# Causal masking of the diagonal score blocks in the attention inner loop (`scores`)

A Trainium2 kernel in Tile, reviewed for correctness before it was run.

## The reference

~~~python
import jax, jax.numpy as jnp
from jax import lax
import numpy as np
D_MODEL = 1024
BATCH = 1
SEQ = 2048
DEPTH = 2
EPS = 1e-6
D_LRU = 384
LRU_HEADS = 6
LRU_HEAD_DIM = D_LRU // LRU_HEADS
CONV_WIDTH = 4
LRU_C = 8.0
MLA_HEADS = 6
QK_NOPE_DIM = 64
QK_ROPE_DIM = 32
V_HEAD_DIM = 64
D_MLA = MLA_HEADS * V_HEAD_DIM
Q_LORA_RANK = 384
KV_LORA_RANK = 256
ROPE_BASE = 10000.0
Q_BLOCK = 128
POOL_WINDOWS = (2, 4, 8, 16)
POOL_GROUP_DIM = 64
D_POOL = POOL_GROUP_DIM * len(POOL_WINDOWS)
D_MIX = D_LRU + D_MLA + D_POOL
IN_SIZES = (D_LRU, D_LRU, Q_LORA_RANK, KV_LORA_RANK, QK_ROPE_DIM, D_MLA, D_POOL, D_POOL)
D_IN = sum(IN_SIZES)
kernel_name = "hybrid_lru_mla_pool_trunk"
def rms_norm(x, g):
    xf = x.astype(jnp.float32)
    y = xf * lax.rsqrt(jnp.mean(xf * xf, axis=-1, keepdims=True) + EPS)
    return (y * g.astype(jnp.float32)).astype(x.dtype)
def rope_tables(seq_len):
    pos = jnp.arange(seq_len, dtype=jnp.float32)
    inv_freq = ROPE_BASE ** (-jnp.arange(0, QK_ROPE_DIM, 2, dtype=jnp.float32) / QK_ROPE_DIM)
    ang = pos[:, None] * inv_freq[None, :]
    return jnp.cos(ang), jnp.sin(ang)
def apply_rope(x, cos, sin):
    shape = (1, x.shape[1]) + (1,) * (x.ndim - 3) + (QK_ROPE_DIM // 2,)
    c = cos.reshape(shape)
    s = sin.reshape(shape)
    xf = x.astype(jnp.float32)
    x1, x2 = jnp.split(xf, 2, axis=-1)
    return jnp.concatenate([x1 * c - x2 * s, x1 * s + x2 * c], axis=-1).astype(x.dtype)
def causal_depthwise_conv(x, w, b):
    S = x.shape[1]
    xp = jnp.pad(x, ((0, 0), (CONV_WIDTH - 1, 0), (0, 0)))
    y = b
    for k in range(CONV_WIDTH):
        y = y + xp[:, k:k + S, :] * w[k]
    return y
def rg_lru(x, w_r, b_r, w_i, b_i, lam):
    B, S, _ = x.shape
    xf = x.astype(jnp.float32)
    xh = xf.reshape(B, S, LRU_HEADS, LRU_HEAD_DIM)
    r = jax.nn.sigmoid(jnp.einsum('bshi,hij->bshj', xh, w_r.astype(jnp.float32)).reshape(B, S, D_LRU) + b_r.astype(jnp.float32))
    i = jax.nn.sigmoid(jnp.einsum('bshi,hij->bshj', xh, w_i.astype(jnp.float32)).reshape(B, S, D_LRU) + b_i.astype(jnp.float32))
    log_a = -LRU_C * r * jax.nn.softplus(-lam.astype(jnp.float32))
    a = jnp.exp(log_a)
    u = jnp.sqrt(-jnp.expm1(2.0 * log_a)) * (i * xf)
    def combine(left, right):
        a_l, h_l = left
        a_r, h_r = right
        return a_l * a_r, a_r * h_l + h_r
    _, h = lax.associative_scan(combine, (a, u), axis=1)
    return h.astype(x.dtype)
def mla(c_q, c_kv, k_r, q_norm_g, w_uq, kv_norm_g, w_ukv, cos, sin):
    B, S, _ = c_q.shape
    q = (rms_norm(c_q, q_norm_g) @ w_uq).reshape(B, S, MLA_HEADS, QK_NOPE_DIM + QK_ROPE_DIM)
    q_nope = q[..., :QK_NOPE_DIM]
    q_rope = apply_rope(q[..., QK_NOPE_DIM:], cos, sin)
    kv = (rms_norm(c_kv, kv_norm_g) @ w_ukv).reshape(B, S, MLA_HEADS, QK_NOPE_DIM + V_HEAD_DIM)
    k_nope = kv[..., :QK_NOPE_DIM]
    v = kv[..., QK_NOPE_DIM:]
    k_rope = apply_rope(k_r, cos, sin)
    scale = (QK_NOPE_DIM + QK_ROPE_DIM) ** -0.5
    outs = []
    for blk in range(S // Q_BLOCK):
        q0 = blk * Q_BLOCK
        q1 = q0 + Q_BLOCK
        s = (jnp.einsum('bqhd,bkhd->bhqk', q_nope[:, q0:q1], k_nope[:, :q1])
             + jnp.einsum('bqhr,bkr->bhqk', q_rope[:, q0:q1], k_rope[:, :q1]))
        s = s.astype(jnp.float32) * scale
        mask = jnp.arange(q1)[None, :] <= (q0 + jnp.arange(Q_BLOCK))[:, None]
        s = jnp.where(mask, s, -1e30)
        p = jax.nn.softmax(s, axis=-1).astype(v.dtype)
        outs.append(jnp.einsum('bhqk,bkhd->bqhd', p, v[:, :q1]))
    return jnp.concatenate(outs, axis=1).reshape(B, S, D_MLA)
def multi_scale_pool(x, w_pool, pool_scale):
    B, S, _ = x.shape
    xf = x.astype(jnp.float32)
    n_seen = jnp.arange(1, S + 1, dtype=jnp.float32)
    outs = []
    for g, w in enumerate(POOL_WINDOWS):
        xg = xf[..., g * POOL_GROUP_DIM:(g + 1) * POOL_GROUP_DIM]
        cs = jnp.cumsum(xg, axis=1)
        lower = jnp.pad(cs, ((0, 0), (w, 0), (0, 0)))[:, :S]
        cnt = jnp.minimum(n_seen, float(w))[None, :, None]
        outs.append((cs - lower) / cnt - xg)
    pooled = jnp.stack(outs, axis=2)
    y = jnp.einsum('bsgi,gij->bsgj', pooled, w_pool.astype(jnp.float32)).reshape(B, S, D_POOL)
    return (y * pool_scale.astype(jnp.float32)).astype(x.dtype)
def setup_inputs(seed: int = 0) -> dict:
    key = jax.random.key(seed)
    ks = jax.random.split(key, 20)
    def nrm(k, shape, scale):
        return scale * jax.random.normal(k, shape, jnp.float32)
    u = jax.random.uniform(ks[9], (DEPTH, D_LRU), jnp.float32, minval=0.9, maxval=0.999)
    s = u ** (1.0 / LRU_C)
    lru_lambda = jnp.log(s) - jnp.log1p(-s)
    return {
        "x": nrm(ks[0], (BATCH, SEQ, D_MODEL), 1.0),
        "norm_g": 1.0 + nrm(ks[1], (DEPTH, D_MODEL), 0.02),
        "w_in": nrm(ks[2], (DEPTH, D_MODEL, D_IN), D_MODEL ** -0.5),
        "conv_w": nrm(ks[3], (DEPTH, CONV_WIDTH, D_LRU), CONV_WIDTH ** -0.5),
        "conv_b": nrm(ks[4], (DEPTH, D_LRU), 0.01),
        "w_rg": nrm(ks[5], (DEPTH, LRU_HEADS, LRU_HEAD_DIM, LRU_HEAD_DIM), LRU_HEAD_DIM ** -0.5),
        "b_rg": nrm(ks[6], (DEPTH, D_LRU), 0.01),
        "w_ig": nrm(ks[7], (DEPTH, LRU_HEADS, LRU_HEAD_DIM, LRU_HEAD_DIM), LRU_HEAD_DIM ** -0.5),
        "b_ig": nrm(ks[8], (DEPTH, D_LRU), 0.01),
        "lru_lambda": lru_lambda,
        "q_norm_g": 1.0 + nrm(ks[10], (DEPTH, Q_LORA_RANK), 0.02),
        "w_uq": nrm(ks[11], (DEPTH, Q_LORA_RANK, MLA_HEADS * (QK_NOPE_DIM + QK_ROPE_DIM)), Q_LORA_RANK ** -0.5),
        "kv_norm_g": 1.0 + nrm(ks[12], (DEPTH, KV_LORA_RANK), 0.02),
        "w_ukv": nrm(ks[13], (DEPTH, KV_LORA_RANK, MLA_HEADS * (QK_NOPE_DIM + V_HEAD_DIM)), KV_LORA_RANK ** -0.5),
        "w_pool": nrm(ks[14], (DEPTH, len(POOL_WINDOWS), POOL_GROUP_DIM, POOL_GROUP_DIM), POOL_GROUP_DIM ** -0.5),
        "pool_scale": 1.0 + nrm(ks[15], (DEPTH, D_POOL), 0.1),
        "w_out": nrm(ks[16], (DEPTH, D_MIX, D_MODEL), D_MIX ** -0.5),
        "final_norm_g": 1.0 + nrm(ks[17], (D_MODEL,), 0.02),
    }
def reference(x, norm_g, w_in, conv_w, conv_b, w_rg, b_rg, w_ig, b_ig, lru_lambda,
              q_norm_g, w_uq, kv_norm_g, w_ukv, w_pool, pool_scale, w_out, final_norm_g):
    S = x.shape[1]
    cos, sin = rope_tables(S)
    offsets = np.cumsum(IN_SIZES)[:-1].tolist()
    for l in range(DEPTH):
        h = rms_norm(x, norm_g[l])
        z = h @ w_in[l]
        za, ga, cq, ckv, kr, gb, zc, gc = jnp.split(z, offsets, axis=-1)
        xa = causal_depthwise_conv(za, conv_w[l], conv_b[l])
        ya = rg_lru(xa, w_rg[l], b_rg[l], w_ig[l], b_ig[l], lru_lambda[l]) * jax.nn.silu(ga)
        yb = mla(cq, ckv, kr, q_norm_g[l], w_uq[l], kv_norm_g[l], w_ukv[l], cos, sin) * jax.nn.silu(gb)
        yc = multi_scale_pool(zc, w_pool[l], pool_scale[l]) * jax.nn.silu(gc)
        y = jnp.concatenate([ya, yb, yc], axis=-1)
        x = x + y @ w_out[l]
    return rms_norm(x, final_norm_g)
_drawn_inputs = setup_inputs
def setup_inputs(seed=0):
    import zlib
    import numpy as np
    out = dict(_drawn_inputs(seed))
    spreads = {}
    factors = {'norm_g': 3.911,
     'b_rg': 8.0,
     'b_ig': 8.0,
     'q_norm_g': 8.0,
     'kv_norm_g': 8.0,
     'final_norm_g': 2.876}
    for name, (base, spread) in spreads.items():
        noise = np.random.default_rng([zlib.crc32(name.encode()), seed]).standard_normal(out[name].shape)
        drawn = base * np.exp(spread * noise) if base else spread * noise
        out[name] = __import__('jax').numpy.asarray(drawn.astype(out[name].dtype))
    for name, factor in factors.items():
        out[name] = (out[name] * factor).astype(out[name].dtype)
    return out
~~~

## The kernel before

This version passed the check below.

Parts that the change does not touch are left out, as marked.

~~~python
import numpy as np
import concourse.bacc as bacc
import concourse.bass as bass
import concourse.tile as tile
from concourse import mybir
from concourse.bass_utils import run_bass_kernel_spmd
F32 = mybir.dt.float32
F32R = mybir.dt.float32r
F16 = mybir.dt.float16
BF16 = mybir.dt.bfloat16
I32 = mybir.dt.int32
AF = mybir.ActivationFunctionType
ALU = mybir.AluOpType
AX = mybir.AxisListType
PSUM = bass.MemoryType.PSUM
DRAM = bass.MemoryType.DRAM
L = 2
D = 1024
S = 2048
C = 512
NC = S // C
KD = D // 128
EPS = 1e-6
LN64 = float(np.log(64.0))
QK_SCALE = float(96.0 ** -0.5)
NZW = 6
LASTC = ((0, 256), (256, 512))
RATES = (6, 5, 5)
WARM = 34
PT = 4
YG = 4
NL = 17
HL = 1
QE = 2
MP = (2, 2, 2, 2)
UL = 3
FINE = 2
BANKS = {"mm": 3, "ax": 2, "sm": 1, "po": 1, "su": 1}
PAR = {}
NPAR = 0
for _n, _w in (("ng", 16), ("prm", 48), ("kg", 4), ("qg", 6), ("pscl", 4), ("fg", 8), ("rcnt", 34)):
    PAR[_n] = (NPAR, _w)
    NPAR += _w
RUNITS = [((p, c), (p, c + 1)) for p in range(3) for c in range(0, NC, 2)]
MAGIC = float(0x5F3759DF)
VH = 129
VW = 6 * VH
QB = 129
def body(nc, tc, a, ctx):
    pool = lambda name, side, **kw: tc.tile_pool(name=name, bufs=1, side=side, reuse_waits="tile", **kw)
    cst = ctx.enter_context(pool("cst", "left"))
    big = ctx.enter_context(pool("big", "left"))
    zwp = ctx.enter_context(pool("zwp", "left"))
    tp = ctx.enter_context(pool("tp", "left"))
    psum = ctx.enter_context(tc.tile_pool(name="psum", bufs=1, space=PSUM))
    dram = ctx.enter_context(tc.tile_pool(name="dram", bufs=1, space=DRAM))
    zwt = [zwp.tile([128, 8 * VW], F16, name=f"zw{i}") for i in range(2)]
    def T(name, dt=F32):
        return tp.tile([128, 512], dt, tag="t", bufs=7, name=name)
    def PS(tag, name):
        return psum.tile([128, 512], F32, tag=tag, bufs=BANKS[tag], name=name)
    def dbg(key, shape):
        if key in a:
            return a[key]
        return dram.tile(shape, F32, name=key)
    idb = cst.tile([128, 128], BF16, name="idb")
    mkk = cst.tile([128, 128], BF16, name="mkk")
    mkq = cst.tile([128, 512], BF16, name="mkq")
    on22 = cst.tile([128, 128], F32R, name="on22")
    ones = on22[:].bitcast(F32)
    idt = cst.tile([128, 128], F32, name="idt")
    junk = cst.tile([128, 512], BF16, name="junk")
    tiny = cst.tile([128, 2], F32, name="tiny")
    gp = cst.tile([128, L, 3, 4], F32, name="gp")
    par = cst.tile([128, NPAR], F32, name="par")
    gs = cst.tile([128, L, KD], F32, name="gs")
    hsc = cst.tile([128, L, 2], F32, name="hsc")
    hinv = cst.tile([128, L], F32, name="hinv")
    gsq = cst.tile([128, L], F32, name="gsq")
    def view(name, *shape):
        o, n = PAR[name]
        v = par[:, o : o + n]
        if len(shape) == 2:
            return v.rearrange("p (a b) -> p a b", a=shape[0])
        if len(shape) == 3:
            return v.rearrange("p (a b c) -> p a b c", a=shape[0], b=shape[1])
        return v
    ng, prm, kg, qg = view("ng", L, KD), view("prm", L, 3, 8), view("kg", L, 2), view("qg", L, 3)
    pscl, fg, rcnt = view("pscl", L, 2), view("fg", KD), view("rcnt", 2, 17)
    one = T("one")
    nc.vector.memset(one[:, 0:128], 1.0)
    nc.vector.tensor_copy(on22[:], one[:, 0:128])
    nc.vector.memset(tiny[:, 0:1], 1e-30)
    nc.vector.memset(tiny[:, 1:2], LN64)
    nc.vector.memset(mkq[:], 0.0)
    def masks():
        idf = T("idf")
        nc.sync.dma_start(idf[:, 0:384], a["masks"])
        nc.vector.tensor_copy(idb[:], idf[:, 0:128])
        nc.vector.tensor_copy(idt[:], idf[:, 0:128])
        nc.vector.tensor_copy(mkq[:, 384:512], idf[:, 128:256])
        nc.vector.tensor_copy(mkk[:], idf[:, 256:384])
    def gate_params(room):
        o, n = PAR["prm"]
        nc.sync.dma_start(room[:, 0:n], a["par"][:, o : o + n])
        pr = room[:, 0:n].rearrange("p (a b c) -> p a b c", a=L, b=3)
        nc.vector.tensor_scalar(gp[:, :, :, 0:2], pr[:, :, :, 5:7], 0.5, None, ALU.mult)
        lam = pr[:, :, :, 7:8]
        sp = room[:, n : n + 15 * L].rearrange("p (a b c) -> p a b c", a=L, b=3)
        e_, y_, q_, w_, m_ = (sp[:, :, :, i : i + 1] for i in range(5))
        nc.scalar.activation(w_, lam, AF.Abs)
        nc.scalar.activation(e_, w_, AF.Exp, scale=-1.0)
        nc.vector.tensor_scalar(q_, e_, 2.0, None, ALU.add)
        nc.vector.reciprocal(q_, q_)
        nc.vector.tensor_tensor(y_, e_, q_, ALU.mult)
        nc.vector.tensor_tensor(q_, y_, y_, ALU.mult)
        nc.vector.tensor_scalar(w_, q_, 1.0 / 19.0, 1.0 / 17.0, ALU.mult, ALU.add)
        for d in (15.0, 13.0, 11.0, 9.0, 7.0, 5.0, 3.0, 1.0):
            nc.vector.tensor_tensor(w_, w_, q_, ALU.mult)
            nc.vector.tensor_scalar(w_, w_, 1.0 / d, None, ALU.add)
        nc.vector.tensor_tensor(w_, w_, y_, ALU.mult)
        nc.vector.tensor_scalar(m_, lam, -1.0, 0.0, ALU.mult, ALU.max)
        nc.vector.tensor_scalar(w_, w_, 2.0, None, ALU.mult)
        nc.vector.tensor_tensor(m_, m_, w_, ALU.add)
        nc.vector.tensor_scalar(gp[:, :, :, 2:3], m_, -4.0, None, ALU.mult)
        nc.vector.tensor_scalar(gp[:, :, :, 3:4], m_, 2.0, None, ALU.mult)
    side = []
    clock = [0]
    def step(item):
        try:
            item[0] = clock[0] + max(1, next(item[1]))
        except StopIteration:
            side.remove(item)
    def spawn(gen):
        item = [clock[0], gen]
        side.append(item)
        step(item)
    def tick():
        clock[0] += 1
        for item in list(side):
            if item[0] <= clock[0]:
                step(item)
    fine = []
    def between():
        if fine and next(fine[0], None) is None:
            fine.pop(0)
    def pow2(ss, out):
        hb = tp.tile([128, 2], I32, tag="p2h", bufs=4, name="hb")
        o = out.bitcast(I32)
        if ss.shape[1] > 1:
            nc.vector.tensor_reduce(out[:, 0:1], ss, AX.X, ALU.add)
            ss = out[:, 0:1]
        nc.vector.tensor_scalar(o[:, 0:1], ss.bitcast(I32), 24, None, ALU.logical_shift_right)
        nc.vector.tensor_scalar(hb[:, 0:1], o[:, 0:1], -1.0, 203.0, ALU.mult, ALU.add)
        nc.vector.tensor_scalar(hb[:, 1:2], o[:, 0:1], 51.0, None, ALU.add)
        nc.vector.tensor_scalar(o, hb[:], 23, None, ALU.logical_shift_left)
    def gains():
        ps = PS("sm", "pp")
        for l in range(L):
            nc.scalar.activation(junk[:, 0:KD], ng[:, l, :], AF.Square, accum_out=gsq[:, l : l + 1])
        nc.tensor.matmul(ps[:, 0:L], ones, gsq[:], start=True, stop=True)
        for l in range(L):
            pow2(ps[:, l : l + 1], hsc[:, l, :])
            nc.vector.tensor_scalar(gs[:, l, :], ng[:, l, :], hsc[:, l, 0:1], 2.0 ** -4, ALU.mult, ALU.mult)
            nc.vector.tensor_scalar(hinv[:, l : l + 1], hsc[:, l, 1:2], 2.0 ** 4, None, ALU.mult)
    def small(name, n=2, dt=F32, bufs=4):
        return cst.tile([128, n], dt, tag=name, bufs=bufs, name=name)
    def prep(srcs, gains, outs, sc, tag="sm", done=None):
        raws = []
        ssq = tp.tile([128, 8], F32, tag="ssq", bufs=4, name="ssq")
        for src in srcs:
            kp, n = src.shape[1], src.shape[2]
            raw = T("raw")
            r = raw[:, 0 : kp * n].rearrange("p (k n) -> p k n", k=kp)
            nc.sync.dma_start(r, src)
            raws.append((raw, r, kp, n))
        yield 1
        for i, (raw, r, kp, n) in enumerate(raws):
            if gains is not None:
                nc.gpsimd.tensor_tensor(r, r, gains[i].unsqueeze(2).broadcast_to([128, kp, n]), ALU.mult)
            nc.scalar.activation(
                junk[:, 0 : kp * n], raw[:, 0 : kp * n], AF.Square, accum_out=ssq[:, i : i + 1]
# ... lines 183 to 185 left out
        n = len(raws)
        nc.tensor.matmul(ps[:, 0:n], ones, ssq[:, 0:n], start=True, stop=True)
        pow2(ps[:, 0:n], sc)
        for (raw, r, kp, n), (hi, lo) in zip(raws, outs):
            nc.scalar.activation(hi, r, AF.Copy, scale=sc[:, 0:1])
            nc.vector.scalar_tensor_tensor(lo, r, sc[:, 0:1], hi, ALU.mult, ALU.subtract)
        if done is not None:
            done()
    def halve(acc, hi, lo):
# ... lines 195 to 197 left out
    def colsum(ps, parts):
        for n, x in enumerate(parts):
            nc.tensor.matmul(ps, on22[:], x, start=n == 0, stop=n == 1)
    def rsqrt_compact(psrc, n, post):
        tr = T("tr")
        w = psrc.shape[1]
        nc.vector.transpose(tr[:, 0:w], psrc)
        v = tp.tile([128, w // 32], F32, tag="rv", bufs=3, name="rv")
        y = tp.tile([128, w // 32], F32, tag="ry", bufs=8, name="ry")
        t = tp.tile([128, w // 32], F32, tag="rt", bufs=3, name="rt")
# ... lines 208 to 227 left out
    krd = [dram.tile([NC, 32, 2, C], F16, name=f"kr{l}") for l in range(L)]
    wodr = [dram.tile([KD, 128, 2, KD, 128], F16, name=f"wo{l}") for l in range(L)]
    xdr = [dbg(f"x{l}", [KD, 128, S]) for l in range(L)]
    PASSES = ((0, 0), (0, 1), (1, 0))
    CS = [slice(c * C, (c + 1) * C) for c in range(NC)]
    swap = [(i + 16) % 32 for i in range(32)]
    def layer_start(l, rinv):
        zt = pool("zt", "right")
        st = {"l": l, "zw": {}, "zt": zt, "zp": zt.__enter__(), "x": a["xT"] if l == 0 else xdr[l - 1]}
        hab = [big.tile([128, 2, KD, S // 2], F16, tag=t, name="h" + t) for t in "AB"]
        st["h"] = lambda i, k, c: hab[c // 2][:, i, k, C * (c % 2) : C * (c % 2) + C]
        def LT(name, dt=F32):
            return st["zp"].tile([128, 528], dt, tag="l", bufs=NL, name=name)
        st["LT"] = LT
        def hstage(c, pace, room=None):
# ... lines 243 to 249 left out
            if l == 0:
                na = 1 if c else 2
                accs = [LT("acc")[:, 0:C] for _ in range(na)] if room is None else [room[-1]]
                for k in range(KD):
                    acc = accs[k % na]
                    if k < na:
                        sq = acc
                    elif room is not None:
                        sq = room[KD + k % 5]
                    else:
# ... lines 260 to 266 left out
                for n, acc in enumerate(accs):
                    nc.tensor.matmul(ps[:], ones, acc, start=n == 0, stop=n == na - 1)
                y = rsqrt_compact(ps[:], D, 1.0)
            else:
# ... lines 271 to 273 left out
            for k in range(KD):
                eng = nc.vector if k % 2 else nc.gpsimd
                eng.tensor_tensor(xs[k], xs[k], rb, ALU.mult)
                hi, lo, g = st["h"](0, k, c), st["h"](1, k, c), gs[:, l, k : k + 1]
# ... lines 278 to 283 left out
    ZSETS = ((0, 3, 15, 16, 17), (1, 4, 11, 13), (2, 5, 12, 14), (6, 7), (8, 9, 10))
    ZORDER = tuple(m for z in ZSETS for m in z)
    def zweight(st, m, tag="sm"):
# ... lines 287 to 291 left out
        def done():
            nc.vector.tensor_tensor(sc[:, 2:3], sc[:, 1:2], hinv[:, l : l + 1], ALU.mult)
            nc.vector.tensor_scalar(sc[:, 3:4], sc[:, 2:3], 0.5, None, ALU.mult)
        ks = (slice(0, 4), slice(4, 8))
        return prep(
            [a["win"][l, m, :, k, :] for k in ks],
            None,
            [(w[:, 0, k, :], w[:, 1, k, :]) for k in ks],
            sc[:, 0:2],
            done=done,
# ... lines 302 to 304 left out
    def zgroup(st, m, c):
# ... lines 306 to 309 left out
        for k in range(KD):
            for i, j in PASSES:
                nc.tensor.matmul(
                    ps[:], w[:, i, k, :], st["h"](j, k, c), start=n == 0, stop=n == 3 * KD - 1
                )
# ... lines 315 to 318 left out
    def layer(st):
        l = st["l"]
        last = l + 1 == L
        LT = st["LT"]
# ... lines 323 to 326 left out
        lsa = mq.tile([128, 11, 528], F32, tag="cqh", name="lsa")
        lsb = mp.tile([128, 7, 528], F32, tag="ckh", name="lsb")
        ssy = cst.tile([128, NC, KD], F32, tag="ssy", bufs=2, name="ssy")
# ... lines 330 to 346 left out
        def lru_weights():
            for j in range(3):
# ... lines 349 to 351 left out
                gw = mq.tile([128, 2, 2, 128], F32R, tag="wq", bufs=3, name="gw")
# ... lines 353 to 361 left out
        halo = cst.tile([128, 3, 4], F32, tag="halo", bufs=1, name="halo")
# ... lines 363 to 366 left out
        def lru_in(j, c, ps, sc):
# ... lines 368 to 379 left out
            for b in range(2):
                pg = PS("ax", "pg")
                for i in range(2):
                    nc.tensor.matmul(pg[:], gws[j][:, i, b, :], xs[b], start=i == 0, stop=i == 1)
                for g, t_ in ((0, tr), (1, ti)):
                    h, o = slice(64 * g, 64 * g + 64), slice(64 * b, 64 * b + 64)
# ... lines 386 to 406 left out
        H = 15
        def pool_weights(j):
# ... lines 409 to 413 left out
            prev = tp.tile([128, 16], F32, tag="phalo", bufs=2, name="prev")
# ... lines 415 to 417 left out
        def pool_in(j, c, ps, sc):
# ... lines 419 to 444 left out
            for n, (i, q) in enumerate(PASSES):
                nc.tensor.matmul(pg[:], pw[:, i, :], (xh, xl)[q][:, 0:C], start=n == 0, stop=n == 2)
            sg, yf, done = pg_[j, c]
            nc.vector.scalar_tensor_tensor(sg, sg, yf[:, 0:1], pg[:], ALU.mult, ALU.mult)
# ... lines 449 to 460 left out
        def latent(kind, i, c, ps, sc):
            n = 2 if kind == "k" else 3
            if kind not in hats:
                nm = "ckh" if kind == "k" else "cqh"
                hats[kind] = (mp if kind == "k" else mq).tile([128, 2, n, S], F16, tag=nm, name=nm)
# ... lines 466 to 492 left out
        wr = mp.tile([128, 2, KD, 32], F16, tag="wr", name="wr")
        krt = mp.tile([128, 2, 512], F16, tag="krt", name="krt")
        def krope():
            ps = PS("ax", "krp")
            n = 0
            for k in range(KD):
                for i, j in PASSES:
                    for c in range(NC):
                        nc.tensor.matmul(
                            ps[32 * c : 32 * c + 32, :],
                            wr[:, i, k, :],
# ... lines 504 to 514 left out
            nc.vector.stream_shuffle(ksw, kr, mask=swap)
            nc.gpsimd.tensor_tensor(kr, kr, ct, ALU.mult)
            nc.gpsimd.tensor_tensor(ksw, ksw, sn, ALU.mult)
            nc.vector.tensor_tensor(kr, kr, ksw, ALU.add)
            nc.scalar.activation(krt[:, 0, :], kr, AF.Copy)
            nc.vector.tensor_tensor(krt[:, 1, :], kr, krt[:, 0, :], ALU.subtract)
            nc.sync.dma_start(krd[l].rearrange("c r i x -> (c r) i x"), krt[:])
        wk = mp.tile([128, 2, 2, 384], F16, name="wk")
        wv = mp.tile([128, 2, 2, 384], F16, name="wv")
# ... lines 524 to 552 left out
        def query_weights():
            ks = (slice(0, 2), slice(2, 3))
            for _ in range(3):
                wq.append(mq.tile([128, 2, 3, 192], F16, tag="wq", bufs=3, name="wq"))
            yield from prep(
                [a["wuq"][l, p, :, k, :] for p in range(3) for k in ks],
                [qg[:, l, k] for p in range(3) for k in ks],
                [(wq[p][:, 0, k, :], wq[p][:, 1, k, :]) for p in range(3) for k in ks],
                qsc[:],
            )
# ... lines 563 to 575 left out
        def head_tiles(p, where, tag):
            t = where.tile([128, 2, 4, S], F16, tag=tag, name=f"kq{p}")
            kq.append(t)
            nc.gpsimd.memset(t[96:97, :, 0, :], 32768.0)
            for h in range(2):
                for i in range(2):
# ... lines 582 to 584 left out
        def split64(p, i, c, ps, scale):
            t = tp.tile([128, 2, 512], F16, tag="t", bufs=7, name="pq")
# ... lines 587 to 590 left out
        def keys(p, c, tag):
            ps = PS(tag, "kps")
            for n in range(6):
                k, (i, j) = n // 3, PASSES[n % 3]
                nc.tensor.matmul(
                    ps[:], wk[:, i, k, 128 * p : 128 * p + 128], hats["k"][:, j, k, CS[c]], start=n == 0, stop=n == 5
                )
            split64(p, 0, c, ps, sig[:, 2:3])
        vt = [t[:].rearrange("p (t h x) -> p t h x", t=8, h=6) for t in zwt]
        def values_of(t, tag):
            ps = PS(tag, "vps")
            for n in range(6):
                k, (i, j) = n // 3, PASSES[n % 3]
                nc.tensor.matmul(
                    ps[:, 0:384], hats["k"][:, j, k, 128 * t : 128 * t + 128], wv[:, i, k, :],
                    start=n == 0, stop=n == 5,
# ... lines 607 to 609 left out
            if t % 8 == 0:
                nc.gpsimd.memset(vt[t // 8][:, :, :, 128:129], 1.0)
            nc.scalar.activation(v[:, :, 64:128], p3, AF.Copy, scale=2.0 ** -11)
            nc.vector.scalar_tensor_tensor(
                v[:, :, 0:64], p3, 2.0 ** -11, v[:, :, 64:128], ALU.mult, ALU.subtract
            )
        def query(p, c, tag):
            ps = PS(tag, "qps")
            for n in range(9):
                k, (i, j) = n // 3, PASSES[n % 3]
                nc.tensor.matmul(
                    ps[:], wq[p][:, i, k, 0:128], hats["q"][:, j, k, CS[c]], start=n == 0, stop=n == 8
                )
            split64(p, 2, c, ps, 2.0 ** -13)
        def q_rope(x, tag):
            units = RUNITS[x]
            ps = PS(tag, "qrp")
            ct, sn, qs = T("ct"), T("sn"), T("qsw")
            nc.sync.dma_start(ct[:], a["rq"][x, 0])
            nc.sync.dma_start(sn[:], a["rq"][x, 1])
            for n in range(9):
                k, (i, j) = n // 3, PASSES[n % 3]
                for u, (p, c) in enumerate(units):
                    nc.tensor.matmul(
                        ps[64 * u : 64 * u + 64, :],
                        wq[p][:, i, k, 128:192],
# ... lines 636 to 639 left out
                    )
            nc.vector.stream_shuffle(qs[:], ps[:], mask=swap)
            nc.vector.scalar_tensor_tensor(ct[:], ps[:], 2.0 ** -13, ct[:], ALU.mult, ALU.mult)
            nc.vector.scalar_tensor_tensor(sn[:], qs[:], 2.0 ** -13, sn[:], ALU.mult, ALU.mult)
            nc.vector.tensor_tensor(ct[:], ct[:], sn[:], ALU.add)
            t = tp.tile([128, 2, 512], F16, tag="t", bufs=7, name="pr")
# ... lines 646 to 649 left out
        def row_max(qc, p, per):
            t = kq[p]
            mx = tp.tile([128, 8, 4], F32, tag="mx", bufs=2, name="mx")
            segs = [(h, j, s) for h in range(2) for j in range(4) for s in range(qc + 1)]
            for x, (h, j, s) in enumerate(segs):
                q0 = qc * C + 128 * j
                n = C if s < qc else 128 * (j + 1)
                pm = PS("ax", "pm")
                nc.tensor.matmul(
                    pm[:, 0:n], t[0:96, h, 2, q0 : q0 + 128], t[0:96, h, 0, s * C : s * C + n], start=True, stop=True
                )
                m = mx[:, 4 * h + j, s : s + 1]
                if s < qc:
                    nc.vector.tensor_reduce(m, pm[:], AX.X, ALU.max)
                else:
# ... lines 665 to 670 left out
            nm = tp.tile([128, 8], F16, tag="nm", bufs=2, name="nm")
            if qc:
                m8 = tp.tile([128, 8], F32, tag="m8", bufs=2, name="m8")
                nc.vector.tensor_reduce(m8[:], mx[:, :, 0 : qc + 1], AX.X, ALU.max)
                src = m8[:]
            else:
# ... lines 677 to 679 left out
            for h in range(2):
                pr = PS("ax", "pr")
                for j in range(4):
                    nc.tensor.matmul(
                        pr[96:97, 128 * j : 128 * j + 128], nm[:, 4 * h + j : 4 * h + j + 1], idb[:],
                        start=True, stop=True, tile_position=(0, 96),
                    )
                nc.scalar.activation(t[96:97, h, 2, CS[qc]], pr[96:97, :], AF.Copy)
        units = [(qc, p) for qc in range(NC) for p in range(3)]
        maxed = set()
        def maxima(us, per):
            for u in us:
                while (u[1], u[0] // 2) not in have:
                    yield 1
                if u not in maxed:
                    yield from row_max(*u, per[u[0]])
                    maxed.add(u)
        def early():
# ... lines 698 to 710 left out
            yield 1
            for qc in range(2):
                yield from row_max(qc, 0, 3)
                maxed.add((qc, 0))
        wosc = []
        def out_prep():
            ks = (slice(0, 4), slice(4, 8))
            for n in range(KD):
                sc = small("wosc", 2, bufs=8)
                parts = [tp.tile([128, 2, 4, 128], F16, tag="t", bufs=7, name="wp") for _ in ks]
                yield from prep(
                    [a["wout"][l, n, :, k, :] for k in ks], None, [(w[:, 0], w[:, 1]) for w in parts], sc[:]
                )
                for k, w in zip(ks, parts):
                    nc.sync.dma_start(wodr[l][n][:, :, k, :], w[:])
                wosc.append(sc)
# ... lines 727 to 738 left out
        for g, (m, c) in enumerate(groups):
            if g < g1 and (g == 0 or (g + HL) % len(ZSETS[0]) == 0):
                nxt = (g + HL) // len(ZSETS[0]) + (1 if l == 0 else 2)
                if nxt < NC:
                    early_room = [lsb[:, 3 + n, 0:C] for n in range(4)] + [lsa[:, (7 + n) % 11, 0:C] for n in range(10)]
                    spawn(st["hstage"](nxt, True, early_room if l == 0 and nxt == 1 else None))
            for ev in events.get(g, ()):
                ev()
# ... lines 747 to 760 left out
                spawn(latent("q", m - 8, c, ps, sc))
            elif m < 13:
                spawn(pool_in(m - 11, c, ps, sc))
            elif m < 15:
                spawn(pool_gate(m - 13, c, ps, sc))
            else:
                spawn(attn_gate(m - 15, c, ps, sc))
            tick()
        while side:
            tick()
        st["zt"].__exit__(None, None, None)
        kqr = pool("kqr", "right")
        kqp = kqr.__enter__()
        head_tiles(1, big, "B")
        turn = [0]
        def bank():
            turn[0] += 1
            return ("mm", "po", "mm", "su", "sm")[turn[0] % 5]
        head_tiles(2, kqp, "C")
        have = {(0, 0)}
        rest = []
        for p in (1, 2):
            for n in range(5):
                rest += [lambda p=p, n=n: keys(p, n, bank())] if n < NC else []
                rest += [lambda t=5 * p + n + 1: values_of(t, bank())]
            if p < QE:
                rest += [lambda p=p: query(p, 0, bank()), lambda p=p: query(p, 1, bank())]
                rest += [lambda p=p: q_rope(2 * p, bank()), lambda p=p: have.add((p, 0))]
        spawn(maxima(units, MP))
        for f in rest:
            f()
            tick()
            between()
        mlk.__exit__(None, None, None)
        ppo = pool("ppo", "right")
        pp = ppo.__enter__()
        wo, ap_ = {}, []
        def out_weights():
            for n in range(KD):
                w = ap_[0].tile([128, 2, KD, 128], F16, tag="wo", bufs=8, name="wo")
                nc.sync.dma_start(w[:], wodr[l][n])
                wo[n] = (w, wosc[n])
                yield 2
        ready = {}
        def finish(qc, p, acc):
            o = T("o")
            o4 = o[:].rearrange("p (j h d) -> p j h d", j=4, h=2)
            sg = T("sg")
            nc.sync.dma_start(sg[:], sgd[l][p, :, CS[qc]])
            r = tp.tile([128, 4, 2], F32, tag="rv", bufs=3, name="r")
            n = 3 * QB + 65
            raw = [T("ar"), T("ar")]
            for a_, w in zip(acc, raw):
                nc.scalar.copy(w[:, 0:n], a_[:, 0:n])
            for h, w in enumerate(raw):
                nc.vector.reciprocal(r[:, :, h], w[:, 64:n:QB])
                b3 = w[:, 65:n].rearrange("p (j x) -> p j x", j=3)
                nc.vector.tensor_tensor(b3[:, :, 64:128], b3[:, :, 64:128], b3[:, :, 0:64], ALU.add)
                nc.vector.tensor_tensor(
                    o4[:, 1:4, h, :], b3[:, :, 64:128], r[:, 1:4, h].unsqueeze(2).broadcast_to([128, 3, 64]), ALU.mult
                )
                nc.scalar.activation(o4[:, 0, h, :], w[:, 0:64], AF.Copy, scale=r[:, 0, h : h + 1])
            yield 1
            pt = PS("ax", "pt")
            for j in range(4):
                nc.tensor.transpose(pt[:, 128 * j : 128 * j + 128], o[:, 128 * j : 128 * j + 128], idt[:])
            y = T("y")
            nc.vector.scalar_tensor_tensor(y[:], pt[:], gbf[:, p : p + 1], sg[:], ALU.mult, ALU.mult)
            emit_y(y[:], 3 + p, qc)
            ready[qc] = ready.get(qc, 0) + 1
        def scores(qc, p, kb, acc):
            t = kq[p]
            o = max(0, kb - 4 * qc) * 128
            qs = slice(qc * C + o, qc * C + C)
            ks = slice(kb * 128, kb * 128 + 128)
            diag = kb >= 4 * qc
            first, end = kb == 0, kb == 4 * qc + 3
            pw_ = pp.tile([128, 2, 512], F32, tag="p32", bufs=3, name="p32")
            ph = pw_[:].bitcast(BF16).rearrange("p h (n e) -> p h n e", e=2)[:, :, :, 1]
            pl = pp.tile([128, 2, 512], F16, tag="pl", bufs=2, name="pl")
            for h in range(2):
                ps = PS("mm", "sps")
                nc.tensor.matmul(ps[:, o:C], t[0:97, h, 0, ks], t[0:97, h, 2, qs], start=True, stop=False)
                nc.tensor.matmul(ps[:, o:C], t[0:96, h, 0, ks], t[0:96, h, 3, qs], start=False, stop=False)
                nc.tensor.matmul(ps[:, o:C], t[0:96, h, 1, ks], t[0:96, h, 2, qs], start=False, stop=not diag)
                if diag:
                    nc.tensor.matmul(ps[:, o : o + 128], idb[:], mkk[:], start=False, stop=True)
                nc.scalar.activation(pw_[:, h, o:C], ps[:, o:C], AF.Exp, scale=sig[:, 4:5], bias=tiny[:, 1:2])
            nc.vector.tensor_tensor(pl[:, :, o:C], pw_[:, :, o:C], ph[:, :, o:C], ALU.subtract)
            parts = (ph, pl)
            def values():
                if first:
                    acc.extend(PS(tag, "av") for tag in ("po", "su"))
                for n, part in enumerate(parts):
                    for h in range(2):
                        v = vt[kb // 8][:, kb % 8, 2 * p + h, :]
                        for j in range(o // 128, 4):
                            w, c = part[:, h, 128 * j : 128 * j + 128], QB * j
                            lo = j > 0 and n == 0
                            nc.tensor.matmul(
                                acc[h][:, c - 64 * lo : c + 65], w, v[:, 64 - 64 * lo : QB],
                                start=first and n == 0 and j == 0, stop=end and n == 1 and j == 3,
                            )
                            if j == 0 and n == 0:
                                nc.tensor.matmul(acc[h][:, 0:64], w, v[:, 0:64], start=False, stop=False)
                if end:
                    spawn(finish(qc, p, acc))
            return values
        rinv = [None] * NC
        hurry = []
        def outproj(c, rate, tags, yb, keep=None):
            ysc = small("ysc", 2, bufs=2)
            ps = PS("ax", "pp")
            nc.tensor.matmul(ps[:, 0:KD], ones, ssy[:, c, :], start=True, stop=True)
            pow2(ps[:, 0:KD], ysc[:])
            for k in range(0, KD, 2):
                yr = [T("yr"), T("yr")]
                for e in range(2):
                    nc.sync.dma_start(yr[e][:], ydr[l][k + e, :, CS[c]])
                yield 1
                for e in range(2):
                    nc.scalar.activation(yb[:, 0, k + e, :], yr[e][:], AF.Copy, scale=ysc[:, 0:1])
                    nc.vector.scalar_tensor_tensor(
                        yb[:, 1, k + e, :], yr[e][:], ysc[:, 0:1], yb[:, 0, k + e, :], ALU.mult, ALU.subtract
                    )
            while c and rinv[c - 1] is None:
                yield 1
            if keep is not None:
                yield from outproj_last(c, rate, yb, ysc, keep)
                return
            acc = tp.tile([128, 512], F32, tag="acc", bufs=1, name="acc")
            q = 0
            for n in range(KD):
                while n not in wo:
                    yield 1
                w, sc = wo[n]
                f = small("of", 1, bufs=4)
                nc.vector.tensor_tensor(f[:], sc[:, 1:2], ysc[:, 1:2], ALU.mult)
                ps = PS("mm" if hurry else tags[n % len(tags)], "ops")
                for m in range(3 * KD):
                    k, (i, j) = m // 3, PASSES[m % 3]
                    nc.tensor.matmul(
                        ps[:], w[:, i, k, :], yb[:, j, k, :], start=m == 0, stop=m == 3 * KD - 1
                    )
                    q += 1
                    if not hurry and q % rate == 0:
                        yield 1
                xr = T("xr")
                nc.sync.dma_start(xr[:], xsrc[n, :, CS[c]])
                nc.vector.scalar_tensor_tensor(xr[:], ps[:], f[:, 0:1], xr[:], ALU.mult, ALU.add)
                nc.sync.dma_start(xdr[l][n, :, CS[c]], xr[:])
                if n == 0:
                    nc.scalar.activation(acc[:], xr[:], AF.Square)
                else:
                    sq = T("sq")
                    nc.scalar.activation(sq[:], xr[:], AF.Square)
                    nc.vector.tensor_tensor(acc[:], acc[:], sq[:], ALU.add)
            parts = halve(acc[:], T("sqh", F32R)[:], T("sql", F32R)[:])
            yield 1
            ps = PS("ax", "pn")
            colsum(ps[:], parts)
            rinv[c] = rsqrt_compact(ps[:], D, 1.0)
        def outproj_last(c, rate, yb, ysc, keep):
            xf, fs = keep(), small("ol", KD, bufs=1)
            for n in range(KD):
                nc.sync.dma_start(xf[:, n, :], xsrc[n, :, CS[c]])
                while n not in wo:
                    yield 1
                nc.vector.tensor_tensor(fs[:, n : n + 1], wo[n][1][:, 1:2], ysc[:, 1:2], ALU.mult)
            q = 0
            for lo, hi in LASTC:
                s, g = slice(lo, hi), slice(c * C + lo, c * C + hi)
                acc = tp.tile([128, 512], F32, tag="acc", bufs=1, name="acc")
                for n in range(KD):
                    ps = PS("mm", "ops")
                    for m in range(3 * KD):
                        k, (i, j) = m // 3, PASSES[m % 3]
                        nc.tensor.matmul(
                            ps[:, s], wo[n][0][:, i, k, :], yb[:, j, k, s],
                            start=m == 0, stop=m == 3 * KD - 1,
                        )
                        q += 1
                        if not hurry and q % rate == 0:
                            yield 1
                    x = xf[:, n, s]
# ... lines 946 to 954 left out
                ps = PS("ax", "pn")
                nc.tensor.matmul(ps[:, s], ones, acc[:, s], start=True, stop=False)
                nc.tensor.matmul(ps[:, s], ones, sq[:, s], start=False, stop=True)
                y = rsqrt_compact(ps[:, s], D, 1.0)
                rb = T("rb")
# ... lines 960 to 977 left out
        def keep():
            return fp_[0].tile([128, KD, C], F32, tag="x", bufs=1, name="xf")
        def out_stream():
            for c in range(NC - 1):
                while ready.get(c, 0) < 3:
                    yield 1
                yb = ap_[0].tile([128, 2, KD, C], F16, tag="yb", bufs=1, name="yb")
# ... lines 985 to 998 left out
        queue = []
        for u, (qc, p) in enumerate(units):
            nk = 4 * qc + 4
            acc = []
            while (qc, p) not in maxed:
                tick()
                between()
            if u == UL:
# ... lines 1007 to 1012 left out
                spawn(out_stream())
            for kb in range(nk):
                queue.append(scores(qc, p, kb, acc))
                if len(queue) > 2:
                    queue.pop(0)()
# ... lines 1018 to 1023 left out
        yb3 = big.tile([128, 2, KD, C], F16, tag="B", name="yb3")
# ... lines 1025 to 1031 left out
        for _ in range(PT):
            tick()
        hurry.append(True)
        tick()
        hurry.clear()
        nst = None
        if not last:
            nst = layer_start(l + 1, rinv)
            for m in ZORDER[:NZW]:
                nst["zw"][m] = None
            def starts():
                yield 2
                yield from nst["hstage"](0, True)
                yield from nst["hstage"](1, True)
            def weights(ms):
                for m in ms:
# ... lines 1048 to 1061 left out
    for _ in range(WARM):
        nc.tensor.matmul(warm[:], mkq[:, 0:128], mkq[:], start=True, stop=True)
    st = layer_start(0, None)
    first = [zweight(st, m) for m in ZORDER[:NZW]]
    spawn(st["hstage"](0, True))
    spawn(first[0])
    tick()
# ... lines 1069 to 1079 left out
def arrange(x, norm_g, w_in, conv_w, conv_b, w_rg, b_rg, w_ig, b_ig, lru_lambda,
            q_norm_g, w_uq, kv_norm_g, w_ukv, w_pool, pool_scale, w_out, final_norm_g):
    f = np.float32
    A = lambda v: np.ascontiguousarray(np.asarray(v))
# ... lines 1084 to 1133 left out
    two = lambda t, c: np.tile(t[:, C * c : C * c + C], (2, 1))
# ... lines 1135 to 1148 left out
def launch(nc, ins, outs):
    from contextlib import ExitStack
    a = {}
    for k, v in ins.items():
        a[k] = nc.dram_tensor(k, v.shape, F32, kind="ExternalInput").ap()
    for k, s in outs.items():
        a[k] = nc.dram_tensor(k, s, F32, kind="ExternalOutput").ap()
    with tile.TileContext(nc) as tc, ExitStack() as ctx:
        body(nc, tc, a, ctx)
    if not nc.is_finalized():
        nc.finalize()
def kernel(**arrays):
    ins = arrange(**arrays)
    nc = bacc.Bacc("TRN2", target_bir_lowering=False, num_devices=1)
    launch(nc, ins, {"out": [KD, 128, S]})
    r = run_bass_kernel_spmd(nc, [ins], core_ids=[0])
# ... lines 1165 to 1167 left out
~~~

## The change

The change takes the causal mask off TensorE. The extra identity-times-`mkk` matmul that closed each diagonal score group is removed, and the exponentials above the diagonal are zeroed in SBUF by one GpSimd `affine_select` covering both heads. The `mkk` constant and its copy are dropped, and every score group now has the same three matmuls. The select runs before the high/low split, so both value parts see exact zeros.

~~~diff
--- before.py
+++ after.py
@@ -63,9 +63,8 @@
         if key in a:
             return a[key]
         return dram.tile(shape, F32, name=key)
     idb = cst.tile([128, 128], BF16, name="idb")
-    mkk = cst.tile([128, 128], BF16, name="mkk")
     mkq = cst.tile([128, 512], BF16, name="mkq")
     on22 = cst.tile([128, 128], F32R, name="on22")
     ones = on22[:].bitcast(F32)
     idt = cst.tile([128, 128], F32, name="idt")
@@ -98,9 +97,8 @@
         nc.sync.dma_start(idf[:, 0:384], a["masks"])
         nc.vector.tensor_copy(idb[:], idf[:, 0:128])
         nc.vector.tensor_copy(idt[:], idf[:, 0:128])
         nc.vector.tensor_copy(mkq[:, 384:512], idf[:, 128:256])
-        nc.vector.tensor_copy(mkk[:], idf[:, 256:384])
     def gate_params(room):
         o, n = PAR["prm"]
         nc.sync.dma_start(room[:, 0:n], a["par"][:, o : o + n])
         pr = room[:, 0:n].rearrange("p (a b c) -> p a b c", a=L, b=3)
@@ -832,21 +830,23 @@
             t = kq[p]
             o = max(0, kb - 4 * qc) * 128
             qs = slice(qc * C + o, qc * C + C)
             ks = slice(kb * 128, kb * 128 + 128)
-            diag = kb >= 4 * qc
             first, end = kb == 0, kb == 4 * qc + 3
             pw_ = pp.tile([128, 2, 512], F32, tag="p32", bufs=3, name="p32")
             ph = pw_[:].bitcast(BF16).rearrange("p h (n e) -> p h n e", e=2)[:, :, :, 1]
             pl = pp.tile([128, 2, 512], F16, tag="pl", bufs=2, name="pl")
             for h in range(2):
                 ps = PS("mm", "sps")
                 nc.tensor.matmul(ps[:, o:C], t[0:97, h, 0, ks], t[0:97, h, 2, qs], start=True, stop=False)
                 nc.tensor.matmul(ps[:, o:C], t[0:96, h, 0, ks], t[0:96, h, 3, qs], start=False, stop=False)
-                nc.tensor.matmul(ps[:, o:C], t[0:96, h, 1, ks], t[0:96, h, 2, qs], start=False, stop=not diag)
-                if diag:
-                    nc.tensor.matmul(ps[:, o : o + 128], idb[:], mkk[:], start=False, stop=True)
+                nc.tensor.matmul(ps[:, o:C], t[0:96, h, 1, ks], t[0:96, h, 2, qs], start=False, stop=True)
                 nc.scalar.activation(pw_[:, h, o:C], ps[:, o:C], AF.Exp, scale=sig[:, 4:5], bias=tiny[:, 1:2])
+            if kb >= 4 * qc:
+                pd = pw_[:, :, o : o + 128]
+                nc.gpsimd.affine_select(
+                    pd, pd, [[0, 2], [1, 128]], ALU.is_ge, 0.0, base=0, channel_multiplier=-1
+                )
             nc.vector.tensor_tensor(pl[:, :, o:C], pw_[:, :, o:C], ph[:, :, o:C], ALU.subtract)
             parts = (ph, pl)
             def values():
                 if first:
~~~

## The check

The check is the build for the chip, then a run in the instruction-level simulator with its race detector on. The run must end, and the outputs must be finite and agree with the reference within bounds. The ways it can end:

A. it passes
B. a data race: two accesses to the same memory (SBUF, PSUM or DRAM) that nothing orders, a PSUM bank conflict among them
C. a semaphore race: a wait that different increments can meet, or an increment or clear that is not ordered with a wait and can change what the wait sees
D. deadlock or hang: instructions wait on each other for ever, whether the build finds the cycle, the simulator stops, or the run times out
E. NaN or inf turns up in an output or on the way
F. wrong values: finite, but they differ from the reference by more than the check allows
G. a read of memory that was never written or still holds another tile's data, or an access out of bounds
H. the build refuses the kernel: no space, an operand or instruction that the hardware rules do not allow, or a check of the builder such as low-precision accumulation
I. the chip stops the program with an error

## The review, before the run

**Index of the select.** A score tile holds keys on partitions and queries on the free axis, because `ks` slices the stationary operand and `qs` the moving one. On a diagonal block, `qc*C + o` equals `kb*128`, so `pw_[:, :, o : o + 128]` holds the queries at the same positions as the keys. The expression with `[[0, 2], [1, 128]]`, base 0 and `channel_multiplier=-1` is query minus key. `is_ge` therefore keeps query >= key and fills the rest with 0.0, for both heads. This is the reference mask. Later columns `o+128:C` are fully causal.

**Ordering.** Two Exp activations write `pw_`, GpSimd rewrites `pd` in place, VectorE reads `pw_` and `ph` into `pl`, and TensorE reads `ph` and `pl` in `values()`. All go through one tile, and `ph` is a bitcast view of it that was already tracked before the change. Code order is Exp, select, subtract, so the semaphores follow. The select comes before the split, so masked entries have `ph` = `pl` = 0.

**Slots.** `p32` keeps three slots and `pl` two. At most three score units are queued before the oldest `values()` runs, as before. The select adds a step within a slot's life, but no slot and no cycle.

**PSUM.** The third matmul now always has `stop=True`. All three write `ps[:, o:C]`, the first with `start=True`. GpSimd touches only SBUF, which it must, since the PSUM page of the Trainium skill gives it no PSUM access.

**Unwritten memory.** Columns below `o` stay unwritten, but the subtract starts at `o` and the value loop at `o // 128`. The third part of `idf` is loaded and unused, which is harmless. `idb` and `mkq` are still built for their other users.

**Numerics, the least trusted place.** Formerly the mask entered PSUM before Exp, so every exponent was bounded by the row maximum. Now Exp runs on raw future scores.

The subtracted maximum comes from `row_max`. Its diagonal branch is not shown, but `mkq` (zeros, then a triangle in 384:512) exists to mask exactly those 128 columns. The maximum therefore covers causal keys only, and nothing bounds a future key against it.

Sizes follow from the inputs:
- `q_norm_g` and `kv_norm_g` are multiplied by 8, so q and k_nope entries have spread near 8.
- The nope dot product over 64 terms has spread 8·64 = 512.
- k_rope comes from z with spread about 3.9, so the 32 rope terms add about sqrt(32)·8·3.9 = 177.
- Together that is about 540, and times 96^-0.5 about 55.

Query 0 of the first block has one causal key, so its maximum is that single score. The largest of 127 future scores is typically 2.5 spreads up, about 140, minus a draw of spread 55. With the bias `LN64` = 4.16, fp32 exp overflows once the gap passes 88.7 − 4.16 = 84.6. One head at row 0 does so in most draws. Over six heads, two layers and the next few rows, an overflow is practically certain.

The ScalarE page of the Trainium skill gives +Inf only for an infinite input to exp. A finite overflow in an fp32 model of exp is also +inf. `nc.scalar.activation(pw_[:, h, o:C], ps[:, o:C], AF.Exp, ...)` thus writes inf into SBUF on the first diagonal block.

The select replaces values rather than multiplying, so the inf should become 0 and never reach `pl`, the value matmuls or the output. If intermediates may be infinite, the final numbers match. If the simulator insists on finite instruction results, the run stops at this activation. A select modelled as a product would give inf·0 = NaN instead. No line clamps the exponent before Exp, so this suspicion stays open.

**Build.** The in-place select has matching shapes and small integer steps. Its positional argument order is a small risk.

A 0.33, B 0.01, C 0.005, D 0.01, E 0.58, F 0.03, G 0.01, H 0.02, I 0.005

Forecast: E

## The result

The version produced NaN or inf.

~~~text
NonfiniteError: dt.float32@sps_4873_set:[[512, 128], [1, 512]]_acted has 32 nonfinite elements, 0.048828125%
~~~

## Why

**The fault.** The change moved the causal mask from before the exponential to after it. In the earlier kernel a diagonal block closed its PSUM group with `nc.tensor.matmul(ps[:, o : o + 128], idb[:], mkk[:], start=False, stop=True)`. The contents of `mkk` are built in left-out lines. As `idb` is evidently an identity, this added the mask to the scores before `AF.Exp` read them.

Now `nc.scalar.activation(pw_[:, h, o:C], ps[:, o:C], AF.Exp, scale=sig[:, 4:5], bias=tiny[:, 1:2])` runs on unmasked scores. `nc.gpsimd.affine_select(` sets the future positions to 0.0 only afterwards.

**Why the exponential overflows.** The first score matmul carries row 96, where `row_max` writes a term made from each query's maximum and `head_tiles` writes a constant. That offset guarantees nothing about scores the maximum was not taken over. The diagonal branch of `row_max` is left out, but `mkq` holds a mask in columns 384:512, so the maximum very likely covers causal keys only. A future key's score can then lie above it.

The gains scaled by 8 give q and k_nope entries of spread about 8.
- The 64 nope terms give a spread of sqrt(64)·8·8 = 512.
- The 32 rope terms give sqrt(32)·8·3.9, about 177.
- Together these make about 542, or about 55 after the factor 96^-0.5.

fp32 exp overflows above about 88.7. The bias `LN64` takes 4.16 of that, so a future score 84.6 above the causal maximum gives inf. Query 0 has one causal key and, in its diagonal block, 127 future ones. The largest of these is commonly about 140 above the mean, so such a gap is ordinary.

**The message.** It names an `sps` tile, the score tile of `scores`, and its `_acted` value, so it concerns the activation's result. The pattern is 128 by 512, or 65536 elements, and 32 of them make 0.048828125%. Full width fits `o` = 0. Of such blocks, the one with `kb == 4 * qc` contains future keys. The others are wholly causal and bounded by the maximum, up to the low-part products and rounding that `row_max` leaves out, so a diagonal block is by far the likelier place. A few dozen overflows agree with only the earliest queries having a low causal maximum.

The check objected to the intermediate value. The select that would have replaced these elements comes later in code order.

**Repair.** None is shown. The smallest supported one restores the removed lines: the `mkk` tile and its `tensor_copy`, `diag`, `stop=not diag` and the mask matmul. With them back, the select is not needed. This is the earlier version, which passed. Another way is to keep the select and clamp the diagonal scores before `AF.Exp`, at a bound that no causal score exceeds; not run. Moving or reordering the select after the activation cannot help.

The slots of `p32` and `pl` and the subtract into `pl` have nothing to do with the fault.

**Not settled.** The message does not give the unit, head or layer, or say whether each element is inf or NaN. Nothing shows whether the select's index and result are right, nor whether the final output would have been correct.

## On a chip

Harm to the output is not shown: by the code, the select should replace the overflowed elements with 0.0 before `pl` or the value matmuls read them. The two ScalarE pages of the Trainium skill (Activation LUTs and activation tables) give exp's result for infinite inputs and say out-of-range inputs are clamped or handled by a saturation cubic, so what the chip writes for a finite input this large is not pinned down. What is established is that the simulator rejects a nonfinite intermediate.

## The review in hindsight

The review was right. The deciding step was to ask what bounded the exponent once the mask moved: "The maximum therefore covers causal keys only, and nothing bounds a future key against it." It then put numbers to the gap, a spread of about 55 against a limit of 84.6, and named the activation on the first diagonal block.

It also separated two questions: whether the final numbers survive, and whether an infinite intermediate is tolerated. It found that the select should discard the inf, and still forecast E because no line clamps the exponent. The full-width pattern in the message agrees with the block it named.

Its premise about `row_max` rests on a branch that is left out, and it said so. The review left open whether the checker inspects intermediates, and gave a pass 0.33. The kernel's code could not answer that, but ending E under The check, "NaN or inf turns up in an output or on the way", pointed to the answer.

## What to carry to other kernels

When a mask moves from before an exponential to after it, work out the largest input the exponential now sees, using the real spread of the inputs. A subtracted row maximum guarantees nothing about elements it was not taken over. Replacing bad values afterwards may save the final numbers, but the nonfinite intermediate has already been produced, and the run above stopped on it.
